# A change to a kernel

A Trainium2 kernel in raw Bass. Each change is traced through the code before it is run; then its result is given, and at the end why.

## The inputs

From the reference program:

~~~python
D_MODEL = 1024
BATCH = 1
SEQ = 512
DEPTH = 2
GRID_W = 64
CTX_LEN = 256
EPS = 1e-6
F_GROUPS = 4
F_GROUP_DIM = D_MODEL // 16
F_WIDTH = F_GROUPS * F_GROUP_DIM
M_HEADS = 4
M_HEAD_DIM = 3 * D_MODEL // 32
M_WIDTH = M_HEADS * M_HEAD_DIM
M_CHUNK = 64
K_CONV = 5
A_HEADS = 4
A_NOPE = 64
A_ROPE = 32
A_V = 3 * D_MODEL // 32
A_WIDTH = A_HEADS * A_V
Q_LORA = D_MODEL // 4
KV_LORA = D_MODEL // 8
Q_BLOCK = 128
ROPE_THETA = 10000.0
MLP_HIDDEN = 4 * D_MODEL
IN_WIDTHS = (F_WIDTH, M_WIDTH, M_WIDTH, M_WIDTH, M_WIDTH, 4 * M_HEADS, Q_LORA, KV_LORA, A_ROPE)
IN_WIDTH = F_WIDTH + 4 * M_WIDTH + 4 * M_HEADS + Q_LORA + KV_LORA + A_ROPE
MIX_WIDTH = F_WIDTH + M_WIDTH + A_WIDTH
N_META = 16
MIX_WIDTH_2 = D_MODEL
FOX_WIDTH = MIX_WIDTH_2 // 2
RET_WIDTH = MIX_WIDTH_2 - FOX_WIDTH
FOX_HEAD_DIM = 64
FOX_HEADS = FOX_WIDTH // FOX_HEAD_DIM
RET_HEADS = 4
RET_HEAD_DIM = RET_WIDTH // RET_HEADS
D_FF = -(-8 * D_MODEL // (3 * 256)) * 256
BLOCK_Q = 128
RET_CHUNK = 128
def setup_inputs(seed=0):
    out = dict(first_inputs(seed))
    for name, value in second_inputs(seed + 1).items():
        if name != "x":
            out[name + "_2"] = value
    return out
def setup_inputs(seed=0):
    import zlib
    import numpy as np
    out = dict(_drawn_inputs(seed))
    spreads = {}
    factors = {'g_norm1': 7.477,
     'g_norm2': 2.779,
     'g_mlstm': 8.0,
     'g_q_norm': 8.0,
     'g_kv_norm': 8.0,
     'ret_gn_2': 4.704,
     'ffn_norm_2': 2.848}
    for name, (base, spread) in spreads.items():
        noise = np.random.default_rng([zlib.crc32(name.encode()), seed]).standard_normal(out[name].shape)
        drawn = base * np.exp(spread * noise) if base else spread * noise
        out[name] = __import__('jax').numpy.asarray(drawn.astype(out[name].dtype))
    for name, factor in factors.items():
        out[name] = (out[name] * factor).astype(out[name].dtype)
    return out
~~~

## The kernel

This version passes the check below. Parts that the changes do not touch are left out, as marked.

~~~python
from contextlib import ExitStack, contextmanager
import numpy as np
import concourse.bass as bass
from concourse import mybir
F32 = mybir.dt.float32
F32R = mybir.dt.float32r
ALU = mybir.AluOpType
ACT = mybir.ActivationFunctionType
AX = mybir.AxisListType
P = 128
D = 1024
KT = D // P
# ... lines 13 to 77 left out
        self.sem, self.base = sem, 0
    def at(self, n):
        return self.base + n
# ... lines 81 to 109 left out
        self.ps = ctx.enter_context(nc.psum_tensor("ps", [P, 8, 512], F32))
# ... lines 111 to 252 left out
        self.arena, self.at = tensor, start
# ... lines 254 to 264 left out
class Modulation:
    def __init__(self, core, l, first, count, ring, rows, lead=0):
        self.core, self.l, self.first, self.count, self.lead = core, l, first, count, lead
# ... lines 268 to 274 left out
        core, g = self.core, self.base + i
# ... lines 276 to 298 left out
        core, g = self.core, self.base + i
# ... lines 300 to 312 left out
    def finish(self, dve):
        core, v, l = self.core, self.core.nc.vector, self.l
        step = Steps(dve, self.steps)
        b0, b1 = self.first, self.first + self.count - self.lead
        dve.wait_ge(core.mod_done, 2 * (self.base + self.count))
        b = core.param[:, P_BMOD + l * MOD_BLOCKS + b0:P_BMOD + l * MOD_BLOCKS + b1]
        mod = core.mod[:].rearrange("p s k c -> p (s k) c")[:, b0:b1, :]
        step(v.tensor_tensor(mod, core.mod_sum[:, b0 + self.lead:b1 + self.lead, :], b[:, :, None].to_broadcast([P, b1 - b0, 2]), ALU.add))
        for n, (g, scale) in enumerate(((P_G1, 1), (P_G2, 4))):
            if b0 <= scale * KT < b1:
                gn = core.param[:, g + l * KT:g + (l + 1) * KT]
                step(v.scalar_tensor_tensor(core.gain[:, n, :, :], core.mod[:, scale, :, :], 1.0,
                                            gn[:, :, None].to_broadcast([P, KT, 2]), ALU.add, ALU.mult))
        self.n = step.n
    def finish_lead(self, dve, t, inner):
        core, n = self.core, self.lead
# ... lines 329 to 341 left out
def setup(core):
# ... lines 343 to 346 left out
    with core.space("mod_ring", [P, MOD_RING * BLOCK]) as ring, core.space("silu_rows", [P, 4, D]) as rows, \
            core.space("sq", [P, 2, ALL]) as tmp:
        mod = Modulation(core, 0, 0, MOD_FIRST, ring[:], rows[:])
        with nc.Block(no_gpsimd_drain=True) as block:
# ... lines 351 to 372 left out
            def _(dve):
# ... lines 374 to 383 left out
                mod.finish(dve)
# ... lines 385 to 391 left out
        self.core, self.tokens = core, tokens
        self.squared = core.counter("tile_squared")
    def square(self, act, tmp, m, i=None, t=0, inner=0):
        core, n = self.core, self.tokens
# ... lines 396 to 399 left out
        core, n = self.core, self.tokens
# ... lines 401 to 417 left out
        self.core, self.tokens, self.gains, self.shifts, self.groups = core, tokens, gains, shifts, groups
# ... lines 419 to 423 left out
        core = self.core
# ... lines 425 to 427 left out
        core, n, groups = self.core, self.tokens, self.groups
# ... lines 429 to 442 left out
        core, n, groups, v = self.core, self.tokens, self.groups, self.core.nc.vector
# ... lines 444 to 509 left out
def out_projection(core, h, mix, tokens, gates, groups, tmp, mod=None):
# ... lines 511 to 514 left out
    with nc.Block(no_gpsimd_drain=True) as block:
# ... lines 516 to 553 left out
        def _(dve):
# ... lines 555 to 569 left out
            if mod:
                dve.wait_ge(core.free.sem, core.free.at(BUFS + OUT_BLOCKS))
                mod.finish(dve)
# ... lines 573 to 579 left out
def squared_relu_mlp(core, norm, acts, tokens, gates, groups, mods):
# ... lines 581 to 586 left out
    with ExitStack() as ctx:
# ... lines 588 to 594 left out
        with nc.Block(no_gpsimd_drain=True) as block:
# ... lines 596 to 649 left out
            def _(dve):
# ... lines 651 to 674 left out
                if mods:
                    dve.wait_ge(core.free.sem, core.free.at(BUFS + QUARTERS * per))
                    mod.finish(dve)
# ... lines 678 to 838 left out
def fourier(core, arena, acts, mix, tokens, norm, l, mod_first, mods):
# ... lines 840 to 853 left out
    with nc.Block(no_gpsimd_drain=True) as block:
# ... lines 855 to 903 left out
        def _(dve):
# ... lines 905 to 912 left out
            if mods:
                mod.all_sums(dve)
                mod.finish(dve)
# ... lines 916 to 923 left out
def latent_attention(core, arena, acts, l, mix, ctx_queries):
# ... lines 925 to 960 left out
    turned_in = core.counter("turned_probs_copied")
# ... lines 962 to 965 left out
    with nc.Block(no_gpsimd_drain=True) as block:
# ... lines 967 to 977 left out
        def _(pe):
# ... lines 979 to 1016 left out
            def scores(u):
                h, t, s0, s1 = units[u]
                if u >= 2:
                    pe.wait_ge(expd.sem, expd.at(u - 1))
                out = core.buf(u)
                for c0 in range(s0 * P, s1 * P, 512):
                    c1 = min(c0 + 512, s1 * P)
                    last = nc.tensor.matmul(out[:, c0 - s0 * P:c1 - s0 * P], qt[0:A_QK, h, t * P:(t + 1) * P],
                                            kt[0:A_QK, h, c0:c1], start=True, stop=True)
                last.then_inc(scored.sem, 1)
            def turn(u):
                h, t, s0, s1 = units[u]
                pe.wait_ge(expd.sem, expd.at(u + 1))
                if u >= 1:
                    pe.wait_ge(turned_in.sem, turned_in.at(u))
                for s in range(s1 - s0):
                    last = nc.tensor.transpose(core.ps[:, 4 + s // 4, (s % 4) * P:(s % 4 + 1) * P],
                                               probs[:, u % 3, s * P:(s + 1) * P], core.ident(P))
                last.then_inc(turned.sem, 1)
            def weigh(u):
                h, t, s0, s1 = units[u]
                pe.wait_ge(turned_in.sem, turned_in.at(u + 1))
                if u >= 2:
                    pe.wait_ge(written.sem, written.at(u - 1))
                for s in range(s0, s1):
                    last = nc.tensor.matmul(core.ps[:, 6 + u % 2, 0:A_V],
                                            probs_t[:, u % 2, (s - s0) * P:(s - s0 + 1) * P],
                                            v[:, s, h * A_V:(h + 1) * A_V], start=s == s0, stop=s == s1 - 1)
                last.then_inc(summed_v.sem, 1)
            scores(0)
            for u in range(len(units)):
                if u + 1 < len(units):
                    scores(u + 1)
                if u:
                    weigh(u - 1)
                turn(u)
            weigh(len(units) - 1)
# ... lines 1054 to 1062 left out
        def _(act):
# ... lines 1064 to 1087 left out
            def exponents(u):
                h, t, s0, s1 = units[u]
                act.wait_ge(peak.sem, peak.at(u + 1))
                if u >= 3:
                    act.wait_ge(turned.sem, turned.at(u - 2))
                nc.scalar.activation(probs[:, u % 3, 0:(s1 - s0) * P], core.buf(u)[:, 0:(s1 - s0) * P], ACT.Exp,
                                     bias=top[:, u:u + 1], accum_out=total[:, u:u + 1]).then_inc(expd.sem, 1)
            exponents(0)
            for u, (h, t, s0, s1) in enumerate(units):
# ... lines 1097 to 1099 left out
                nc.scalar.activation(probs_t[:, u % 2, 0:(s1 - s0) * P],
                                     core.ps[:, 4:6, :].rearrange("p b n -> p (b n)")[:, 0:(s1 - s0) * P],
                                     ACT.Copy).then_inc(turned_in.sem, 1)
                if u + 1 < len(units):
                    exponents(u + 1)
# ... lines 1105 to 1110 left out
        def _(dve):
# ... lines 1112 to 1153 left out
            def finish(u):
                h, t, s0, s1 = units[u]
                dve.wait_ge(summed_v.sem, summed_v.at(u + 1))
                nc.vector.tensor_scalar(y[:, t, h * A_V:(h + 1) * A_V], core.ps[:, 6 + u % 2, 0:A_V],
                                        inv[:, u:u + 1], None, ALU.mult).then_inc(written.sem, 1)
            peak_of(0)
            for u in range(len(units)):
# ... lines 1161 to 1163 left out
                if u:
                    finish(u - 1)
                dve.wait_ge(expd.sem, expd.at(u + 1))
                step(nc.vector.reciprocal(inv[:, u:u + 1], total[:, u:u + 1]))
            finish(len(units) - 1)
# ... lines 1169 to 1171 left out
    for s, k in ((tables, 48), (lora_in, 32), (rotated, 1), (squared, 3), (summed, 2), (root, 2), (normed, 2), (qk_psum, 2 * A_HEADS + TT),
                 (qk_copied, 2 * A_HEADS + TT), (scored, n), (peak, n), (expd, n), (turned, n), (turned_in, n),
# ... lines 1174 to 1191 left out
def mlstm_inputs(core, arena, acts, l, m, acc):
# ... lines 1193 to 1204 left out
    turned_in = core.counter("values_copied")
# ... lines 1206 to 1209 left out
    act_chain, exponents = core.counter("gate_act_steps"), core.counter("gate_exponents")
# ... lines 1211 to 1215 left out
    with nc.Block(no_gpsimd_drain=True) as block:
# ... lines 1217 to 1224 left out
        def _(pe):
            def turn(n):
                pe.wait_ge(core.free.sem, core.free.at(BUFS + heads2 + n + 2))
                if n:
                    pe.wait_ge(turned_in.sem, turned_in.at(n))
                for t in range(TT):
                    last = nc.tensor.transpose(out_t[:, t * P:(t + 1) * P], flat[:, n % 2, t * P:(t + 1) * P],
                                               core.ident(P))
                last.then_inc(turned.sem, 1)
            for j in range(MLSTM_BLOCKS):
# ... lines 1235 to 1237 left out
                if j > heads2 + 1:
                    turn(j - heads2 - 2)
            turn(turns - 1)
            pe.wait_ge(turned_in.sem, turned_in.at(turns))
# ... lines 1242 to 1251 left out
        def _(act):
# ... lines 1253 to 1290 left out
            act.wait_ge(exponents.sem, exponents.at(1))
# ... lines 1292 to 1294 left out
        def _(dve):
# ... lines 1296 to 1339 left out
            def gates_end():
# ... lines 1341 to 1346 left out
                v.tensor_scalar(m.top, m.peak, -1.0, None, ALU.mult).then_inc(exponents.sem, 1)
# ... lines 1348 to 1364 left out
            for n in range(turns):
# ... lines 1366 to 1373 left out
                if n >= 3:
                    c = (n - 3) * P
                    nc.vector.tensor_copy(m.out_gate[:, :, c:c + P], by_t).then_inc(turned_in.sem, 1)
# ... lines 1377 to 1383 left out
                last.then_inc(turned_in.sem, 1)
# ... lines 1385 to 1397 left out
    exponents.close(1)
# ... lines 1399 to 1402 left out
    turned_in.close(turns)
    k_turned.close(TT)
def mlstm(core, arena, scratch, m, mix, ctx_out):
# ... lines 1406 to 1415 left out
    part, both = a(1, M_HEADS * (M_DIM + 1)), a(2, M_HEADS * (M_DIM + 1))
# ... lines 1417 to 1446 left out
    with nc.Block(no_gpsimd_drain=True) as block:
# ... lines 1448 to 1465 left out
        def _(pe):
# ... lines 1467 to 1475 left out
            def weigh(u):
                d, i, t = steps_all[u]
                n = n_out(u)
                if n >= 2:
                    pe.wait_ge(w_exp.sem, w_exp.at(n - 1))
                mask = core.const[:, C_UPPER:C_UPPER + P] if d == 0 else core.const[:, C_LOWER:C_LOWER + P]
                nc.tensor.matmul(core.ps[:, n % 2, :], core.ident(P), mask[:, None, :].to_broadcast([P, M_HEADS, P]),
                                 start=True, stop=False)
                for h in range(M_HEADS):
                    last = nc.tensor.matmul(core.ps[:, n % 2, h * P:(h + 1) * P], select[0:ROWS, d * M_HEADS + h, :],
                                            tile(m.top, t), start=False, stop=h == M_HEADS - 1)
                last.then_inc(weights_p.sem, 1)
                if n >= 2:
                    pe.wait_ge(scored.sem, scored.at(n - 1))
                for h in range(M_HEADS):
                    last = nc.tensor.matmul(core.ps[:, 2 + n % 2, h * P:(h + 1) * P], tile(m.k[0:M_DIM, h, :], t),
                                            tile(m.q[0:M_DIM, h, :], t), start=True, stop=True)
                last.then_inc(scores_p.sem, 1)
# ... lines 1494 to 1522 left out
            weigh(outs[0])
            for u in range(len(steps_all)):
                n = n_out(u)
                if u in outs and n + 1 < len(outs):
                    weigh(outs[n + 1])
# ... lines 1528 to 1658 left out
FOX_SLOT, FOX_LAST = 5, 18
# ... lines 1660 to 1662 left out
SCORE_SLOTS, SUM_SLOTS = (19, 21, 24, 28), (20, 22, 25, 29)
# ... lines 1664 to 1670 left out
def hybrid_mixers(core, arena, acts, norm, l, h_hi, h_lo):
# ... lines 1672 to 1678 left out
    y_ret, score = reuse(LT + 1, RET_HEADS * RET_DIM), reuse(LT + 1, SEQ2)
    y_fox = a(LT + 1, FOX_HEADS * FOX_DIM)
    flat = a(2, SEQ2)
    norm.tmp = flat
    fv = a(LT + 1, FOX_HEADS * FOX_DIM)
    probs = a(3, 2 * (2 * P + META))
    early = Alloc(probs.rearrange("p r n -> p (r n)"))
    lf, tmp = (early(1, SEQ2)[0:FOX_HEADS, 0, :] for _ in range(2))
    c_row = a(1, SEQ2)[0:FOX_HEADS, 0, :]
    probs_t = a(2, 6 * P)
    top, total, inv = (a(1, (LT + 1) * FOX_HEADS)[:, 0, :] for _ in range(3))
    qk = a(2 * RET_HEADS, SEQ2)
    cos, sin = a(1, SEQ2)[:, 0, :], a(1, SEQ2)[:, 0, :]
    decay = a(RET_HEADS, SEQ2)
    rv, gate = a(LT + 1, 2, RET_DIM), a(LT + 1, 2, RET_DIM)
    work = a(2, SEQ2)
    sig = a(1, SEQ2)[:, 0, :]
    gain = a(1, RET_HEADS)[:, 0, :]
    mean, var = a(RET_HEADS, LT + 1), a(RET_HEADS, LT + 1)
    sq_buf = work.rearrange("p a b -> p (a b)")[:, 0:(LT + 1) * RET_DIM].rearrange("p (t n) -> p t n", t=LT + 1)
    half = RET_DIM // 2
    ret_scale, fox_scale = float(RET_DIM) ** -0.5, float(FOX_DIM) ** -0.5
    real_keys = lambda t: (t + 1) * P if t < LT else 0
    units = []
    for p in range(MIX_HEADS):
        for t in (0, 1):
            units.append(((2 * p, 2 * p + 1), t))
        for t in (2, 3):
            units += [((2 * p,), t), ((2 * p + 1,), t)]
        units.append(((2 * p, 2 * p + 1), LT))
    n_units = len(units)
    per_pair = n_units // MIX_HEADS
    rows = lambda u: TOKEN_TILES[units[u][1]][1]
    real = lambda u: real_keys(units[u][1])
    heads_of = lambda u: enumerate(units[u][0])
    size = lambda u: len(units[u][0])
    column = lambda u: sum(len(hs) for hs, _ in units[:u])
    columns = lambda ap, u: ap[0:rows(u), column(u):column(u) + size(u)]
    slot_unit = lambda j, s: 2 * (j - FOX_SLOT) + s
    is_unit = lambda u: 0 <= u < n_units
    pairs = [(LT, 0, LAT, META), (LT, LAT, META, 0)] + [(s, s * P, LAT - s * P, 0) for s in range(LT)]
    ret_part = lambda j: divmod(j - RET_FIRST, 4) if j >= RET_FIRST else (None, None)
    fox_part = lambda j: divmod(j - 1, 3) if 1 <= j < RET_FIRST else (None, None)
    is_v = lambda j: fox_part(j)[1] == 2
    is_rv, is_gate = (lambda j: ret_part(j)[1] == 2), (lambda j: ret_part(j)[1] == 3)
# ... lines 1724 to 1730 stand in the diff
    scored, peak, expd = core.counter("scores_ready"), core.counter("row_max_ready"), core.counter("probs_ready")
    turned, turned_in = core.counter("probs_turned"), core.counter("turned_probs_copied")
    summed_v, written = core.counter("attention_ready"), core.counter("attention_written")
    summed_c = core.counter("c_ready")
    block_turned, block_copied = core.counter("values_turned"), core.counter("values_copied")
    tables, rotated = core.counter("tables_in"), core.counter("ret_rotated")
    gate_in, scores_p = core.counter("ret_gate_in"), core.counter("ret_scores")
    weighted, summed = core.counter("ret_weighted"), core.counter("ret_sums")
    copied, moment, root = core.counter("ret_copied"), core.counter("ret_variance"), core.counter("ret_root")
    ready, tail = core.counter("ret_ready"), core.counter("ret_tail_cleared")
    y_turned, y_copied, hi_done = core.counter("y_turned"), core.counter("y_copied"), core.counter("y_hi_ready")
    score_ps = core.ps[:, 4:6, :].rearrange("p b n -> p (b n)")
    area = core.ps[:, 6:8, :].rearrange("p b n -> p (b n)")
    sums_at = 6 * P
    with nc.Block(no_gpsimd_drain=True) as block:
        @block.sync
        def _(sp):
            core.feed(sp, MIX_BLOCKS)
        @block.gpsimd
        def _(pool):
            pool.dma_start(cos, dram["ret_cos"]).then_inc(tables.sem, 16)
            pool.dma_start(sin, dram["ret_sin"]).then_inc(tables.sem, 16)
            pool.dma_start(decay, dram["ret_decay"]).then_inc(tables.sem, 16)
            for h in range(RET_HEADS):
                pool.dma_start(gain[:, h:h + 1], dram["ret_gn"][l, 0, h * P:(h + 1) * P][:, None]).then_inc(tables.sem, 16)
            pool.wait_ge(core.added.sem, core.added.at(0))
            pool.memset(fq[FOX_DIM:FOX_DIM + 1, :, :, :], 1.0).then_inc(ones_in.sem, 1)
            pool.wait_ge(ones_in.sem, ones_in.at(1))
            pool.memset(gate[:, LT, :, :], 0.0).then_inc(tail.sem, 1)
            pool.wait_ge(summed_c.sem, summed_c.at(1))
            for h in range(FOX_HEADS):
                p, e = divmod(h, 2)
                if p >= RING_PAIRS:
                    pool.wait_ge(expd.sem, expd.at((p - RING_PAIRS + 1) * per_pair))
                pool.dma_start(fk[FOX_DIM:FOX_DIM + 1, p % RING_PAIRS, e, :], c_row[h:h + 1, :]).then_inc(
                    (c_in if p < RING_PAIRS else c_late).sem, 16)
            pool.wait_ge(written.sem, written.at(n_units))
            pool.memset(y_ret[:, LT, :], 0.0).then_inc(tail.sem, 1)
        @block.tensor
        def _(pe):
            norm.on_pe(pe)
            free = lambda j: pe.wait_ge(core.free.sem, core.free.at(j + 1))
            def area_free(units_done, blocks_done, sums_done):
                if units_done:
                    pe.wait_ge(written.sem, written.at(units_done))
                if blocks_done:
                    pe.wait_ge(block_copied.sem, block_copied.at(blocks_done))
                if sums_done:
                    pe.wait_ge(copied.sem, copied.at(sums_done))
            def scores(u):
                c, n = TOKEN_TILES[units[u][1]]
                if u >= 1:
                    pe.wait_ge(expd.sem, expd.at(u))
                r = real(u)
                mask = core.const[:, C_LOWER:C_LOWER + P]
                for e, h in heads_of(u):
                    slot = h // 2 % RING_PAIRS
                    if h // 2 < RING_PAIRS:
                        pe.wait_ge(c_in.sem, c_in.at(16 * 2 * RING_PAIRS))
                    else:
                        pe.wait_ge(c_late.sem, c_late.at(16 * (FOX_HEADS - 2 * RING_PAIRS)))
                    out, qs = score_ps[:, e * 512:], fq[0:FOX_DIM + 1, slot, h % 2, c:c + n]
                    ks = fk[0:FOX_DIM + 1, slot, h % 2, :]
                    if r:
                        nc.tensor.matmul(out[:, 0:r], qs, ks[:, 0:r], start=True, stop=False)
                        nc.tensor.matmul(out[:, r - P:r], core.ident(P), mask, start=False, stop=True)
                    last = nc.tensor.matmul(out[0:n, r:r + META], qs, ks[:, LAT:SEQ2], start=True, stop=r > 0)
                    if not r:
                        last = nc.tensor.matmul(out[0:n, 0:META], core.ident(META), mask[0:META, 0:META], start=False,
                                                stop=True)
                last.then_inc(scored.sem, 1)
            def turn(u, blocks_done):
                n, r = rows(u), real(u)
                pe.wait_ge(expd.sem, expd.at(u + 1))
                area_free(u, blocks_done, 0)
                for e, _ in heads_of(u):
                    p0, a0 = e * (r + META), e * (r + P)
                    for s in range(r // P):
                        nc.tensor.transpose(area[:, a0 + s * P:a0 + (s + 1) * P],
                                            probs[:, u % 3, p0 + s * P:p0 + (s + 1) * P], core.ident(P))
                    last = nc.tensor.transpose(area[0:META, a0 + r:a0 + r + n], probs[0:n, u % 3, p0 + r:p0 + r + META],
                                               core.ident(n))
                last.then_inc(turned.sem, 1)
            def weigh(u):
                n, r = rows(u), real(u)
                pe.wait_ge(turned_in.sem, turned_in.at(u + 1))
                for e, h in heads_of(u):
                    out = area[0:n, sums_at + e * FOX_DIM:sums_at + (e + 1) * FOX_DIM]
                    hc, a0 = slice(h * FOX_DIM, (h + 1) * FOX_DIM), e * (r + P)
                    for s in range(r // P):
                        nc.tensor.matmul(out, probs_t[:, u % 2, a0 + s * P:a0 + (s + 1) * P], fv[:, s, hc],
                                         start=s == 0, stop=False)
                    last = nc.tensor.matmul(out, probs_t[0:META, u % 2, a0 + r:a0 + r + n], fv[0:META, LT, hc],
                                            start=r == 0, stop=True)
                last.then_inc(summed_v.sem, 1)
# ... lines 1826 to 1832 stand in the diff
                n = h * len(pairs) + i
                c, kr = TOKEN_TILES[s]
                if n >= 2:
                    pe.wait_ge(weighted.sem, weighted.at(n - 1))
                if i == 0:
                    pe.wait_ge(rotated.sem, rotated.at(2 * h + 2))
                    pe.wait_ge(expd.sem, expd.at(n_units))
                nc.tensor.matmul(core.ps[0:kr, 4 + n % 2, 0:nq], qk[:, 2 * h + 1, c:c + kr],
                                 qk[:, 2 * h, q0:q0 + nq], start=True, stop=True).then_inc(scores_p.sem, 1)
            def ret_sums(h, blocks_done):
                pe.wait_ge(weighted.sem, weighted.at((h + 1) * len(pairs)))
                area_free(n_units, blocks_done, h)
                for t, (c, tr) in enumerate(TOKEN_TILES):
                    keys = [LT] + (list(range(t + 1)) if t < LT else [])
                    for i, s in enumerate(keys):
                        kr = TOKEN_TILES[s][1]
                        last = nc.tensor.matmul(area[0:tr, t * P:(t + 1) * P], score[0:kr, s, c:c + tr],
                                                rv[0:kr, s, h % 2, :], start=i == 0, stop=i == len(keys) - 1)
                last.then_inc(summed.sem, 1)
            product_pair(core, pe, 0, 0, UNROLL, KT, acts, SEQ2, free, norm.wait_tile(pe))
            pe.wait_ge(ones_in.sem, ones_in.at(1))
            for j in range(2, MIX_BLOCKS):
                w = core.arrived(pe, 0, j)
                free(j)
                blocks_done = sum(b < j - 1 for b in to_turn)
# ... lines 1858 to 1876 stand in the diff
            turn_block(MIX_BLOCKS - 1, RET_HEADS)
            pe.wait_ge(core.free.sem, core.free.at(BUFS + MIX_BLOCKS))
            for b, y in enumerate((y_fox, y_ret)):
                if b:
                    pe.wait_ge(ready.sem, ready.at(RET_HEADS))
                for t, (c, tr) in enumerate(TOKEN_TILES):
                    n = b * (LT + 1) + t
                    if n >= 4:
                        pe.wait_ge(y_copied.sem, y_copied.at(n - 3))
                    for i in range(4):
                        last = nc.tensor.transpose(core.ps[:, n % 4, i * P:i * P + tr], y[0:tr, t, i * P:(i + 1) * P],
                                                   core.ident(tr))
                    last.then_inc(y_turned.sem, 1)
        @block.scalar
        def _(act):
            norm.on_act(act)
            step = Steps(act, act_chain)
            def forget_gates():
                bias = core.param[0:FOX_HEADS, P_BF + l:P_BF + l + 1]
                g = core.buf(0)[0:FOX_HEADS, :]
                step(nc.scalar.activation(like_psum(lf, SEQ2), in_psum(g, SEQ2), ACT.Identity, bias=bias))
                nc.scalar.activation(like_psum(tmp, SEQ2), in_psum(g, SEQ2), ACT.Abs, bias=bias).then_inc(core.free.sem, 1)
                act.wait_ge(core.free.sem, core.free.at(BUFS + 1))
                step(nc.scalar.activation(tmp, tmp, ACT.Exp, scale=-1.0))
                step(nc.scalar.activation(tmp, tmp, ACT.Ln, bias=core.ones[0:FOX_HEADS, 0:1]))
            def evacuate(j):
                if j in rotates:
                    return
                core.computed(act, 0, j)
                if by_dve(j - 1):
                    act.wait_ge(core.free.sem, core.free.at(BUFS + j))
                p, part = fox_part(j)
                if part in (0, 1):
                    dst = (fq, fk)[part]
                    for e in range(2):
                        last = nc.scalar.activation(like_psum(dst[0:FOX_DIM, p % RING_PAIRS, e, :], SEQ2),
                                                    in_psum(core.buf(j)[e * FOX_DIM:(e + 1) * FOX_DIM, :], SEQ2),
                                                    ACT.Copy, scale=(fox_scale, 1.0)[part])
                    last.then_inc(core.free.sem, 1)
                elif is_v(j) or is_rv(j):
                    n = to_turn.index(j)
                    if n >= 2:
                        act.wait_ge(block_turned.sem, block_turned.at(n - 1))
                    nc.scalar.activation(like_psum(flat[:, n % 2, :], SEQ2), in_psum(core.buf(j), SEQ2),
                                         ACT.Copy).then_inc(core.free.sem, 1)
# ... lines 1922 to 1927 left out
            def exponents(u):
                n, w = rows(u), real(u) + META
                act.wait_ge(peak.sem, peak.at(u + 1))
                if u >= 3:
                    act.wait_ge(turned.sem, turned.at(u - 2))
                for e, _ in heads_of(u):
                    c = column(u) + e
                    last = nc.scalar.activation(probs[0:n, u % 3, e * w:(e + 1) * w], score_ps[0:n, e * 512:e * 512 + w],
                                                ACT.Exp, bias=top[0:n, c:c + 1], accum_out=total[0:n, c:c + 1])
                last.then_inc(expd.sem, 1)
            def copy_probs(u):
                n, r = rows(u), real(u)
                act.wait_ge(turned.sem, turned.at(u + 1))
                if u >= 2:
                    act.wait_ge(summed_v.sem, summed_v.at(u - 1))
                width = size(u) * (r + P)
                by_head = lambda ap: ap[:, 0:width].rearrange("p (e n) -> p e n", e=size(u))
                dst = probs_t[:, u % 2, :]
                if r:
                    nc.scalar.activation(by_head(dst)[:, :, 0:r], by_head(area)[:, :, 0:r], ACT.Copy)
                nc.scalar.activation(by_head(dst[0:META, :])[:, :, r:r + n], by_head(area[0:META, :])[:, :, r:r + n],
                                     ACT.Copy).then_inc(turned_in.sem, 1)
            def copy_sums(h):
                act.wait_ge(summed.sem, summed.at(h + 1))
                act.wait_ge(tail.sem, tail.at(2))
                token_major_copies(lambda o, i: nc.scalar.activation(o, i, ACT.Copy), area,
                                   y_ret[:, :, h * RET_DIM:(h + 1) * RET_DIM]).then_inc(copied.sem, 1)
            def roots(h):
                act.wait_ge(moment.sem, moment.at(h + 1))
                nc.scalar.activation(var[:, h, :], var[:, h, :], ACT.Sqrt, bias=core.eps[:, 0:1],
                                     scale=1.0 / RET_DIM).then_inc(root.sem, 1)
            def copy_hi(n):
                b, t = divmod(n, LT + 1)
                c, tr = TOKEN_TILES[t]
                act.wait_ge(y_turned.sem, y_turned.at(n + 1))
                nc.scalar.activation(h_hi[:, 4 * b:4 * b + 4, c:c + tr],
                                     core.ps[:, n % 4, :].rearrange("p (i n) -> p i n", i=4)[:, :, 0:tr],
                                     ACT.Copy).then_inc(hi_done.sem, 1)
            for j in range(1, MIX_BLOCKS + 1):
                u = slot_unit(j, 0)
                if is_unit(u):
                    exponents(u)
                if j == 1:
                    core.part_hi(act, 0, j + 1)
                    core.computed(act, 0, 0)
                    forget_gates()
# ... lines 1974 to 1984 stand in the diff
                        roots(SUM_SLOTS.index(j))
            for n in range(2 * (LT + 1)):
                copy_hi(n)
                if n == 2:
                    roots(RET_HEADS - 1)
        @block.vector
        def _(dve):
            v = nc.vector
            norm.on_dve(dve, norm.tmp)
            step = Steps(dve, chain)
            bc = lambda ap: ap[:, :, None].to_broadcast([P, LT + 1, RET_DIM])
            lo, hi = slice(0, half), slice(half, RET_DIM)
            def forget_sums():
                dve.wait_ge(act_chain.sem, act_chain.at(3))
                step(v.scalar_tensor_tensor(lf, lf, 0.0, tmp, ALU.min, ALU.subtract))
                meta, reals = slice(LAT, SEQ2), slice(0, LAT)
                step(v.tensor_tensor_scan(tmp[:, meta], lf[:, meta], lf[:, meta], 0.0, ALU.add, ALU.bypass))
                step(v.tensor_tensor_scan(tmp[:, reals], lf[:, reals], lf[:, reals], tmp[:, SEQ2 - 1:SEQ2], ALU.add,
                                          ALU.bypass))
                v.tensor_scalar(c_row, tmp, -1.0, None, ALU.mult).then_inc(summed_c.sem, 1)
            def peak_of(u):
                n, w = rows(u), real(u) + META
                dve.wait_ge(scored.sem, scored.at(u + 1))
                src = score_ps[0:n, 0:w]
                if size(u) == 2:
                    src = score_ps[0:n, :].rearrange("p (e n) -> p e n", e=2)[:, :, 0:w]
                v.tensor_reduce(columns(top, u), src, AX.X, ALU.max, negate=True).then_inc(peak.sem, 1)
            def finish(u):
                n, t, c = rows(u), units[u][1], column(u)
                dve.wait_ge(summed_v.sem, summed_v.at(u + 1))
                for e, h in heads_of(u):
                    last = v.tensor_scalar(y_fox[0:n, t, h * FOX_DIM:(h + 1) * FOX_DIM],
                                           area[0:n, sums_at + e * FOX_DIM:sums_at + (e + 1) * FOX_DIM],
                                           inv[0:n, c + e:c + e + 1], None, ALU.mult)
                last.then_inc(written.sem, 1)
            def invert(u):
                dve.wait_ge(expd.sem, expd.at(u + 1))
                step(v.reciprocal(columns(inv, u), columns(total, u)))
            def rotate(j):
                n = rotates.index(j)
                core.computed(dve, 0, j)
                if n == 0:
                    dve.wait_ge(tables.sem, tables.at(16 * (3 + RET_HEADS)))
                    dve.wait_ge(core.free.sem, core.free.at(BUFS + j))
                pv = lambda r: in_psum(core.buf(j)[r, :], SEQ2)
# ... lines 2030 to 2037 left out
            def gate_flat(j):
                h, n = ret_part(j)[0], to_turn.index(j)
                dve.wait_ge(gate_in.sem, gate_in.at(h + 1))
                dve.wait_ge(core.free.sem, core.free.at(BUFS + j))
                dve.wait_ge(block_turned.sem, block_turned.at(n - 1))
                v.scalar_tensor_tensor(like_psum(flat[:, n % 2, :], SEQ2), in_psum(core.buf(j), SEQ2), gain[:, h:h + 1],
                                       like_psum(sig, SEQ2), ALU.mult, ALU.mult).then_inc(core.free.sem, 1)
            def copy_block(j):
                n = to_turn.index(j)
                dve.wait_ge(block_turned.sem, block_turned.at(n + 1))
                if is_v(j):
                    p = fox_part(j)[0]
                    dst = fv[:, :, p * P:(p + 1) * P]
                else:
                    h = ret_part(j)[0]
                    dst = (rv if is_rv(j) else gate)[:, :, h % 2, :]
                    if is_rv(j) and h >= 2:
                        dve.wait_ge(summed.sem, summed.at(h - 1))
                    if is_gate(j) and h == 0:
                        dve.wait_ge(tail.sem, tail.at(1))
                token_major_copies(v.tensor_copy, area, dst).then_inc(block_copied.sem, 1)
                dve.wait_ge(block_copied.sem, block_copied.at(n + 1))
            def weight_scores(h):
                if h:
                    dve.wait_ge(summed.sem, summed.at(h))
                for i, (s, q0, nq, c) in enumerate(pairs):
                    n, kr = h * len(pairs) + i, TOKEN_TILES[s][1]
                    dve.wait_ge(scores_p.sem, scores_p.at(n + 1))
                    v.scalar_tensor_tensor(score[0:kr, s, q0:q0 + nq], core.ps[0:kr, 4 + n % 2, 0:nq], ret_scale,
                                           decay[0:kr, h, c:c + nq], ALU.mult, ALU.mult).then_inc(weighted.sem, 1)
            def group_norm(h):
                o = y_ret[:, :, h * RET_DIM:(h + 1) * RET_DIM]
                dve.wait_ge(copied.sem, copied.at(h + 1))
                step(v.tensor_reduce(mean[:, h, :], o, AX.X, ALU.add))
                step(v.tensor_scalar(mean[:, h, :], mean[:, h, :], 1.0 / RET_DIM, None, ALU.mult))
                step(v.tensor_tensor(o, o, bc(mean[:, h, :]), ALU.subtract))
                step(v.tensor_tensor(sq_buf, o, o, ALU.mult))
                v.tensor_reduce(var[:, h, :], sq_buf, AX.X, ALU.add).then_inc(moment.sem, 1)
                step(v.tensor_tensor(o, o, gate[:, :, h % 2, :], ALU.mult))
                dve.wait_ge(root.sem, root.at(h + 1))
                step(v.reciprocal(var[:, h, :], var[:, h, :]))
                v.tensor_tensor(o, o, bc(var[:, h, :]), ALU.mult).then_inc(ready.sem, 1)
                dve.wait_ge(ready.sem, ready.at(h + 1))
            def rest(n):
                b, t = divmod(n, LT + 1)
                c, tr = TOKEN_TILES[t]
                dve.wait_ge(hi_done.sem, hi_done.at(n + 1))
                v.tensor_tensor(h_lo[:, 4 * b:4 * b + 4, c:c + tr],
                                core.ps[:, n % 4, :].rearrange("p (i n) -> p i n", i=4)[:, :, 0:tr],
# ... lines 2087 to 2097 stand in the diff
                    forget_sums()
                if j - 1 in rotates:
# ... lines 2100 to 2109 stand in the diff
                    copy_block(j - 1)
                if is_unit(u + 1):
                    invert(u + 1)
                if j in SUM_SLOTS:
                    group_norm(SUM_SLOTS.index(j))
            for n in range(2 * (LT + 1)):
                rest(n)
            chain.close(step.n)
    core.close(MIX_BLOCKS, MIX_BLOCKS)
    norm.close()
    n_turn, n_pairs = len(to_turn), RET_HEADS * len(pairs)
    for s in (scored, peak, expd, turned, turned_in, summed_v, written):
        s.close(n_units)
    for s, k in ((act_chain, 3), (c_in, 16 * 2 * RING_PAIRS), (c_late, 16 * (FOX_HEADS - 2 * RING_PAIRS)), (ones_in, 1), (summed_c, 1),
                 (block_turned, n_turn), (block_copied, n_turn), (tables, 16 * (3 + RET_HEADS)), (rotated, len(rotates)),
                 (gate_in, RET_HEADS), (scores_p, n_pairs), (weighted, n_pairs), (summed, RET_HEADS),
                 (copied, RET_HEADS), (moment, RET_HEADS), (root, RET_HEADS), (ready, RET_HEADS), (tail, 2),
                 (y_turned, 2 * (LT + 1)), (y_copied, 2 * (LT + 1)), (hi_done, 2 * (LT + 1))):
        s.close(k)
def load_meta(core):
    nc = core.nc
    meta = core.counter("meta_in")
    sq = Squares(core, SEQ2)
    with core.space("sq", [P, 2, ALL]) as tmp:
        with nc.Block(no_gpsimd_drain=True) as block:
            @block.sync
            def _(sp):
                sp.dma_start(core.x[:, :, LAT:SEQ2], core.dram["meta"]).then_inc(meta.sem, 16)
            @block.scalar
            def _(act):
                act.wait_ge(meta.sem, meta.at(16))
                for m in range(KT):
                    sq.square(act, tmp, m)
            @block.gpsimd
            def _(pool):
                for m in range(KT):
                    sq.add(pool, tmp, m)
    sq.close(KT)
    meta.close(16)
def store(core, result):
    stored = core.counter("result_stored")
    with core.nc.Block(no_gpsimd_drain=True) as block:
        @block.sync
        def _(sp):
            sp.dma_start(core.dram["out"], result[:, :, 0:LAT]).then_inc(stored.sem, 16)
            sp.wait_ge(stored.sem, 16)
def build(nc, dram, stop=None):
    with ExitStack() as ctx:
        core = Core(nc, ctx, dram)
# ... lines 2159 to 2382 left out
~~~

## The check

Each version is built for the chip and then run in the instruction-level simulator with its race detector on. The run must end, and the outputs must be finite and agree with the reference within bounds. A version can fail by a data race, a semaphore race, a deadlock, NaN or inf, wrong values, a read of memory that it has not written, or a refusal by the build. The simulator fills memory that was never written with NaN and refuses most reads of bytes that still belong to an earlier tile. The race detector takes semaphore waits and drains, with what follows from them, as order. Queue order serves between TensorE's matmuls and transposes, except in the row-tile case below; on another engine it does not order a compute instruction's write after an earlier compute instruction's read, whatever the distance. It also counts as data races, when nothing orders them, two engines on one PSUM bank and 32-partition quadrant, reads included; two matmuls from different row tiles of one tiling mode into one bank and quadrant; and two Pool instructions in which different Q7 cores both read or both write the same 16 partitions, the cores being counted from each operand's start partition. A wait on an engine's compute instruction covers its earlier compute instructions. Most reads of SBUF or PSUM bytes last written under another tensor's name are refused, padding included.

## Change 1, to the kernel above

~~~diff
--- before.py
+++ after.py
@@ -1724,7 +1724,8 @@
     to_turn = [j for j in range(MIX_BLOCKS) if is_v(j) or is_rv(j) or is_gate(j)]
     rotates = [j for j in range(MIX_BLOCKS) if ret_part(j)[1] in (0, 1)]
     by_dve = lambda j: j in rotates or is_gate(j)
-    weighed_by = lambda j, s: min(max(slot_unit(j, s), 0), n_units)
+    turned_by = lambda j: min(max(slot_unit(j, 1), 0), n_units)
+    weighed_by = lambda j: min(max(slot_unit(j, 1) - 1, 0), n_units)
     chain, act_chain = core.counter("mix_steps"), core.counter("mix_act_steps")
     c_in, c_late = core.counter("c_in_keys"), core.counter("c_in_late_keys")
     ones_in = core.counter("fox_ones_in")
@@ -1826,7 +1827,9 @@
             def turn_block(j, sums_done):
                 n = to_turn.index(j)
                 pe.wait_ge(core.free.sem, core.free.at(BUFS + j + 1))
-                area_free(weighed_by(j + 1, 1), n, sums_done)
+                if turned_by(j + 1):
+                    pe.wait_ge(turned_in.sem, turned_in.at(turned_by(j + 1)))
+                area_free(weighed_by(j + 1), n, sums_done)
                 turn_tokens(core, flat[:, n % 2, :], area).then_inc(block_turned.sem, 1)
             def ret_score(h, i):
                 s, q0, nq, _ = pairs[i]
@@ -1858,19 +1861,20 @@
                 for k in range(KT):
                     s = k // 4
                     u = slot_unit(j, s)
-                    if k % 4 == 0 and is_unit(u):
-                        scores(u)
+                    if k % 4 == 0:
+                        if is_unit(u - 2):
+                            weigh(u - 2)
+                        if is_unit(u):
+                            scores(u)
+                        if is_unit(u - 1):
+                            turn(u - 1, blocks_done)
                     last = tile_product(nc, core.buf(j), w, k, KT, acts, SEQ2)
                     if k == KT - 1:
                         last.then_inc(core.done, 1)
-                    if k % 4 == 0 and is_unit(u - 1):
-                        weigh(u - 1)
                     if k == 1 and j in SUM_SLOTS:
                         ret_sums(SUM_SLOTS.index(j), blocks_done)
                     if k == 5 and j - 1 in to_turn:
                         turn_block(j - 1, sum(b <= j for b in SUM_SLOTS))
-                    if k % 4 == 3 and is_unit(u):
-                        turn(u, blocks_done + (s == 1 and j - 1 in to_turn))
                     if k < len(pairs) and j in SCORE_SLOTS:
                         ret_score(SCORE_SLOTS.index(j), k)
             ret_sums(RET_HEADS - 1, len(to_turn) - 1)
@@ -1974,11 +1978,12 @@
                 else:
                     evacuate(j - 1)
                     core.part_hi(act, 0, j + 1)
+                if is_unit(u - 1):
+                    copy_probs(u - 1)
+                if is_unit(u + 1):
+                    exponents(u + 1)
                 if is_unit(u):
                     copy_probs(u)
-                if is_unit(u + 1):
-                    exponents(u + 1)
-                    copy_probs(u + 1)
                 if j in SUM_SLOTS:
                     copy_sums(SUM_SLOTS.index(j))
                     if j < MIX_BLOCKS:
@@ -2087,11 +2092,10 @@
                                 h_hi[:, 4 * b:4 * b + 4, c:c + tr], ALU.subtract).then_inc(y_copied.sem, 1)
             for j in range(1, MIX_BLOCKS + 1):
                 u = slot_unit(j, 0)
+                if is_unit(u - 2):
+                    finish(u - 2)
                 if is_unit(u):
                     peak_of(u)
-                if is_unit(u - 1):
-                    finish(u - 1)
-                if is_unit(u):
                     invert(u)
                 core.part_lo(dve, 0, j + 1)
                 if j == 1:
@@ -2100,10 +2104,10 @@
                     rotate(j - 1)
                 if is_gate(j - 1):
                     gate_flat(j - 1)
+                if is_unit(u - 1):
+                    finish(u - 1)
                 if is_unit(u + 1):
                     peak_of(u + 1)
-                if is_unit(u):
-                    finish(u)
                 if j in SCORE_SLOTS:
                     weight_scores(SCORE_SLOTS.index(j))
                 if j - 1 in to_turn:
~~~

### Trace

1. The diff, hunk by hunk.
   - `weighed_by(j)` now counts `slot_unit(j,1)-1`, and `turned_by(j)` is new. Both feed waits only.
   - `turn_block` waits on `turned_in`, then on `written`, before it writes `area` (banks 6 and 7).
   - PE: at `k % 4 == 0` the order is `weigh(u-2)`, `scores(u)`, `turn(u-1, blocks_done)`. The old `weigh(u-1)` after the tile and the old `turn(u, blocks_done + ...)` at `k % 4 == 3` go.
   - ACT: `copy_probs(u-1)`, `exponents(u+1)`, `copy_probs(u)`.
   - DVE: `finish(u-2)` heads the block, and `finish(u-1)` stands before `peak_of(u+1)` and `weight_scores`.

2. Sizes. Each head pair makes 2 + 4 + 1 = 7 units. `FOX_HEADS` is 8, so there are four pairs and 28 units. That fits `FOX_SLOT, FOX_LAST = 5, 18`: fourteen blocks of two slots, with unit 27 at block 18, s=1. `pairs` has 2 + 4 = 6 entries. Three fox blocks per pair put V blocks at 3, 6, 9, 12, and RET_FIRST at 13.

3. First trips. Block 5: PE runs `scores(0)` at k=0, then `scores(1)` and `turn(0)` at k=4. ACT runs `exponents(0)`, `exponents(1)`, `copy_probs(0)`. DVE runs `peak_of(0)`, `invert(0)`, `peak_of(1)`, `invert(1)`. `scores(1)` needs `expd` 1, which ACT supplies at the head. Block 6, k=0: `weigh(0)` has `turned_in` 1. `scores(2)` needs `expd` 2. `turn(1)` needs `written` 1, from DVE `finish(0)` at its head. At k=4, `weigh(1)` needs `copy_probs(1)`, which ACT reaches after `exponents(2)`. No cycle here.

4. Does `probs` (three slots) or `probs_t` (two slots) get overwritten early? `exponents(5)` waits `turned.at(4)`, covering `turn(3)`, whose read of slot 1 was slot 4%3 = 1's predecessor. Correction: unit 5 uses slot 2, last used by unit 2, and `turned.at(4-1+1)` for u=5 is `at(3)`, covering unit 2. `probs_t` slot u%2 is held by `summed_v.at(u-1)`, which covers unit u-2. Both close.

5. Is `area` safe between units? `turn(u-1)` writes columns 0 up to at most 768. It follows `weigh(u-2)`, whose `turned_in` wait covers ACT's read of unit u-2, and it waits `written` u-1, covering `finish(u-2)`. `weigh(u-2)` rewrites `sums_at = 768`; the earlier `turn(u-2)` already waited for `finish(u-3)`. Unit against unit is closed.

6. Is `area` safe between a block and a unit? Take V block 6 and PE block 7 (u0 = 4). At k=4: `weigh(3)`, `scores(5)`, `turn(4)`. At k=5, `turn_block(6)` waits `turned_in` at `turned_by(7)` = 5 and `written` at `weighed_by(7)` = 4, then writes `area`. So entry is guarded: `copy_probs(4)` and `finish(3)` are finished.

7. Exit from that state. The next `area` writer is `weigh(4)` at block 8, k=0. Its only wait is `turned_in.at(5)`, met before `turn_block(6)`. The reader of the turned block is DVE `copy_block(6)` in DVE iteration 7, after `peak_of(5)`, signalling `block_copied`. The PE wait on `block_copied` sits in `turn(5, blocks_done)`, after `weigh(4)`. The removed `turn(u, blocks_done + (s == 1 and j - 1 in to_turn))` at k=7 used to take that wait before any weigh.

8. Do the two share a bank and quadrant? `copy_block` reads through `token_major_copies(v.tensor_copy, area, dst)`. The same helper reads what `ret_sums` puts at `area[0:tr, t*P:(t+1)*P]`. For t = 4 that is partitions 0 to 15, columns 512 to 639, in bank 7. `weigh(4)` has 128 rows and writes columns 768 to 831, also bank 7, quadrants 0 to 3. Bytes differ, but bank 7 quadrant 0 is common to a DVE read and a PE write. The Trainium skill's PSUM page makes a TensorE write and a VectorE access on one bank and quadrant a collision even at disjoint columns.

9. Could another wait order them? `free(8)` waits for the evacuation of block 6, done by ACT and not by `copy_block`. `arrived(pe, 0, 8)` is left out; the block's DVE part is `part_lo(dve, 0, 8)`, in iteration 7 before `copy_block(6)`, so a wait on it would not cover the copy. `scores(6)` waits `expd.at(6)`, which rests on `peak_of(5)`, also earlier, and comes after `weigh(4)` anyway. No printed line orders the pair. The same pattern returns for blocks 9 and 12 and the later turned blocks.

10. The tail, block 19, where `SCORE_SLOTS` starts. PE k=0: `weigh(26)`, `turn(27)`, `ret_score(0,0)`. k=1: `ret_score(0,1)`. k=2: n=2 waits `weighted.at(1)`. `weigh(27)` comes only at k=4 (u = 29). DVE iteration 19 runs `finish(26)`, then `finish(27)`, which waits `summed_v.at(28)`, and only afterwards `weight_scores(0)`, the source of `weighted`. PE at k=2 needs DVE, and DVE needs PE at k=4. This is a closed cycle on every schedule. The old order issued `weigh(27)` at k=0 and had no such cycle.

11. Weighing. Two faults stand: the unordered bank 7 accesses at block 8 and the hang at block 19. Neither depends on a lucky schedule if the detector judges by order, since no chain joins `copy_block(6)` to `weigh(4)`. Execution reaches block 8 long before block 19, so the data race is expected first. The hang is the alternative if the detector reports only after the run ends or if an unseen wait in `arrived` covers the copy.

Verdict before the run: it fails with a data race (chance of passing: 2 in 100).

### Result

The version failed with a data race.

~~~text
PsumBankConflict: PSUM bank conflict (core 0): DVE READ(ps) and the earlier PE WRITE(ps) both use PSUM bank 7, partitions 0-31, and nothing orders them: the earlier instruction is PE instruction #8903 and engine DVE is only synchronized with PE instructions through #8887.
Prior Instruction I-12139 :  PE Matmult out=[dt.float32@ps_set+3840:[[4096, 128], [1, 64]]] in=[dt.float32@arena_33_set+11488:[[28300, 128], [1, 64]], dt.float32@arena_33_set+15056:[[28300, 128], [1, 128]]] start_tensor_calc=False stop_tensor_calc=False tile_size=(128, 128) tile_position=(0, 0) 
Current Instruction I-14411 : DVE TensorCopy out=[dt.float32@arena_33_set+12128:[[28300, 16], [1, 128]]] in=[dt.float32@ps_set+3584:[[4096, 16], [1, 128]]]  update:S[values_copied]++1
~~~

## Trying a fix

Steps 7 and 8 found this: PE #8903 is `weigh`'s write at `ps` +3840 (`sums_at`), and the DVE read at +3584 is `copy_block`'s 16-partition tail. `weigh` needs the `block_copied` wait first. Step 10's hang needs `weigh(27)` issued before `ret_score` waits on `weighted`.

~~~diff
--- before.py
+++ after.py
@@ -1863,5 +1863,6 @@
                     u = slot_unit(j, s)
                     if k % 4 == 0:
-                        if is_unit(u - 2):
+                        if is_unit(u - 2) and u <= n_units:
+                            area_free(0, blocks_done, 0)
                             weigh(u - 2)
                         if is_unit(u):
@@ -1869,4 +1870,6 @@
                         if is_unit(u - 1):
                             turn(u - 1, blocks_done)
+                        if u == n_units:
+                            weigh(u - 1)
                     last = tile_product(nc, core.buf(j), w, k, KT, acts, SEQ2)
                     if k == KT - 1:
~~~

At block 8 `blocks_done` is 2, so `weigh(4)` follows `copy_block(6)`, which needs PE only through block 7, k=5. At block 19, k=0, `weigh(27)` follows `turn(27)`, whose `written` wait covers `finish(26)`; `finish(27)` and `weight_scores(0)` can then run. Every unit is still weighed once, so counts hold. The new risk is PE waiting for `copy_probs(27)` behind `part_hi(act, 0, 20)`, whose waits are left out; the existing k=4 weighs rest on the same order, so it looks small. Chance of passing: 88 in 100.

The patched version passed the check.

The pass shows that the detector finds nothing unordered around `weigh` and that block 19 ends; the patched version was not run on a chip. The patch cures the race with true order. It gives up the deferred `weigh` for unit 27: PE waits for `copy_probs(27)` before the first product of block 19. The hang was never run alone, so that hunk is not proven. The forecast's `part_hi` remark guessed at left-out lines.

## Why change 1 failed

The case turns on one rule: two engines on one PSUM bank and 32-partition quadrant need an order, whatever the columns. It stands in the check's text and in the Trainium skill's PSUM page, which makes the overlap a hardware error, so on a chip the run could end with that error and wrong data (not run). Before the change, the `turn` at k=7 waited for the block's copy ahead of the next weigh.

The trace in hindsight. The forecast was right. Steps 7 to 9 decided it, naming the pair that the message's offsets fit. Step 4 is false where it says `exponents(5)` "waits `turned.at(4)`": the code gives u-2 = 3, so `turned.at(3)`, which the step then reaches. Its "read of slot 1" is wrong too: `turn(3)` reads 3%3 = 0. The sum in its correction, `4-1+1`, is 4 and not 3. Step 9 says too much with "the later turned blocks": after 9 and 12 the pattern returns only for blocks 15 and 16, since the last weigh, `weigh(27)`, is in block 19 and the next block, 19, is turned in block 20.

Step 9 leaned on left-out lines for `arrived`; the message settles that no such wait ordered the pair. The hang of step 10 recounts correctly, but no run shows it.

To carry over. When a software pipeline is deepened or reordered over a shared PSUM area, check for each moved writer that the wait for the other user's reader still comes before it, counting by bank and quadrant and not by columns. Then check that the in-order queues still cannot wait on each other at the last trips.
